# A change to a kernel

A Trainium2 kernel in raw Bass for eight cores. Each change is traced through the code before it is run; then its result is given, and at the end why.

## The inputs

From the reference program:

~~~python
D_MODEL = 1024
BATCH = 1
SEQ = 512
DEPTH = 1
GDN_HEADS = 4
GDN_DK = 64
GDN_DV = 64
GDN_CONV = 4
GDN_CHUNK = 64
MOBA_HEADS = 4
MOBA_HD = 64
MOBA_BLOCK = 256
MOBA_TOPK = 3
MOBA_QCHUNK = 32
MLA_HEADS = 4
MLA_Q_LORA = 192
MLA_KV_LORA = 128
MLA_NOPE = 64
MLA_ROPE = 32
MLA_V = 64
MLA_QBLOCK = 128
ROPE_THETA = 10000.0
S5_GROUP = 16
S5_GROUPS = 16
S5_WIDTH = S5_GROUP * S5_GROUPS
S5_STATE = 64
D_FF = 2816
FFN_CONV = 3
EPS = 1e-6
GDN_W = GDN_HEADS * GDN_DV
MOBA_W = MOBA_HEADS * MOBA_HD
MLA_W = MLA_HEADS * MLA_V
D_MIX = GDN_W + MOBA_W + MLA_W + S5_WIDTH
SPLITS = (GDN_HEADS * GDN_DK, GDN_HEADS * GDN_DK, GDN_W, GDN_W, GDN_HEADS, GDN_HEADS,
          MOBA_W, MOBA_W, MOBA_W,
          MLA_Q_LORA, MLA_KV_LORA, MLA_ROPE,
          S5_WIDTH)
N_IN = sum(SPLITS)
kernel_name = 'hymba_style_hybrid_trunk'
~~~

The reference program's inputs, by name, type and shape, before any split over the cores:

~~~text
x: float32 [1, 512, 1024]
norm1_g: float32 [1, 1024]
w_in: float32 [1, 1024, 2408]
gdn_conv_w: float32 [1, 4, 768]
gdn_a_log: float32 [1, 4]
gdn_dt_bias: float32 [1, 4]
gdn_norm_g: float32 [1, 64]
mla_q_norm_g: float32 [1, 192]
mla_w_uq: float32 [1, 192, 384]
mla_kv_norm_g: float32 [1, 128]
mla_w_ukv: float32 [1, 128, 512]
s5_lam_re: float32 [1, 16, 64]
s5_lam_im: float32 [1, 16, 64]
s5_b_re: float32 [1, 16, 64, 16]
s5_b_im: float32 [1, 16, 64, 16]
s5_c_re: float32 [1, 16, 16, 64]
s5_c_im: float32 [1, 16, 16, 64]
s5_d: float32 [1, 16, 16]
s5_log_dt: float32 [1, 16]
s5_glu_w: float32 [1, 256, 256]
s5_glu_b: float32 [1, 256]
w_out: float32 [1, 1024, 1024]
norm2_g: float32 [1, 1024]
ffn_w_up: float32 [1, 1024, 5632]
ffn_conv_w: float32 [1, 3, 5632]
ffn_w_down: float32 [1, 2816, 1024]
final_norm_g: float32 [1024]
~~~

## The kernel

This version passes the check below. Parts that the changes do not touch are left out, as marked.

~~~python
import math
from contextlib import ExitStack
import numpy as np
import concourse.bass as bass
from concourse import mybir
F32 = mybir.dt.float32
BF16 = mybir.dt.bfloat16
ALU = mybir.AluOpType
ACT = mybir.ActivationFunctionType
AX = mybir.AxisListType
CORES = 8
RING = 3
STRIP = 64
P = 128
L = 512
OWN = L // CORES
HALO = 2
WIN = OWN + HALO
W0 = L - WIN
PAD = WIN
D = 1024
KD = D // P
H = 4
HD = 64
PAIRS = H // 2
CH = 64
NCH = L // CH
QC = 2
QT = QC * CH
CONV = 4
QW = QT + CONV
LEVELS = 6
QLORA, KVLORA, ROPE, MLA_QK = 192, 128, 32, 96
G, GW, NS = 16, 16, 64
ST = G * NS // P
PROBS = 3
BLK = 4
DFF = 2816
JF = DFF // P
UPG = JF // 2
EPS = 1e-6
BIG = 1e30
ROUND = 1.5 * 2.0 ** 23
TWO_PI = (6.28125, 1.9350051879882812e-3, 3.0199159819567529e-7)
A_Q, A_K, A_V, A_Z, A_A, A_B, M_Q, M_K, M_V, C_Q, C_KV, C_KR, S_U = (
    0, 256, 512, 768, 1024, 1028, 1032, 1288, 1544, 1800, 1992, 2120, 2152)
MIX_ORDER = [6, 7, 2, 3, 4, 5, 0, 1]
FILL = ["bt", "lt0", "lt1", "lt2", "lt3", "uA", "uB", "z 0", "mk0", "z 1", "mk1", "su", "cq", "horner 0", "bu 0",
        "css", "zm", "bu 1", "kvss", "cqn 0", "scan 0", "mlaq", "mlak0", "mlak1", "y 0", "gelu 0",
        "mlavA", "mlavB", "glu 0", "glu 1", "score 0", "score 1", "diag 0", "score 2", "diag 1"]
LEAD = 0
PACE = (0.0, 0.114, 0.339, 0.424, 0.552, 0.625, 0.714, 0.803, 1.0)
CONSTS = [("ident", P), ("zeros", HALO), ("istack", CH), ("blockones", P), ("dmask", CH), ("level", LEVELS * CH),
          ("selbc", 2 * P), ("seltok", 16), ("scanmask", L), ("steps", P), ("ropec", L), ("ropes", L), ("bmask", 2),
          ("mask", L)]
CO, _at = {}, 0
for _n, _w in CONSTS:
    CO[_n] = _at
    _at += _w
CONST_COLS = _at
VECS = [("n1", KD), ("n2", KD), ("conv", CONV * 6), ("qn", 2), ("kvn", 1), ("glub", 2), ("sd", 2), ("gn", 1), ("lre", ST),
        ("lim", ST), ("ldt", ST), ("dtb", 1), ("alog", 1), ("sign", 1), ("taps", 3 * 2 * JF), ("b", 2 * ST * GW), ("c", 2 * ST * GW)]
VO, _at = {}, 0
for _n, _w in VECS:
    VO[_n] = _at
    _at += _w
VEC_COLS = _at
UNIT = 4 * D
IN_UNITS = 6
U_TOK, U_LATE = 2, 5
U_OUT0 = IN_UNITS
U_FFN0 = U_OUT0 + 2
DPU = 4
DOWNS = -(-JF // DPU)
FFN_ORDER = [("up", 0), ("up", 1)]
for _n in range(DOWNS):
    FFN_ORDER += [("up", _g) for _g in (2 * _n + 2, 2 * _n + 3) if _g < UPG] + [("down", _n)]
UNITS = U_FFN0 + len(FFN_ORDER)
WARM = 3
WUQ, WUKV, WGLU = 2 * D, 3 * D, 3 * D + 512
def constants(core):
    c = np.zeros((P, CONST_COLS), np.float32)
    def put(name, a):
        c[:a.shape[0], CO[name]:CO[name] + a.shape[1]] = a
    r = np.arange(P)
    j, i = r[:, None] % CH, np.arange(CH)[None, :]
    put("ident", np.eye(P, dtype=np.float32))
    put("istack", (j == i).astype(np.float32))
    put("blockones", (r[:, None] // HD == r[None, :] // HD).astype(np.float32))
    put("dmask", np.where(i >= j, 0.0, -BIG).astype(np.float32))
    for l in range(LEVELS):
        s = 1 << l
        m = (j > i) & (i // (2 * s) == j // (2 * s)) & (i // s != j // s)
        c[:, CO["level"] + CH * l:CO["level"] + CH * (l + 1)] = m
    for p in range(PAIRS):
        for a in range(2):
            h = 2 * p + a
            for base in (0, 32):
                c[base + h, CO["selbc"] + P * p + HD * a:CO["selbc"] + P * p + HD * (a + 1)] = 1.0
            for q in range(4):
                c[32 * q + h, CO["seltok"] + 8 * a + 2 * q + p] = 1.0
    put("scanmask", np.broadcast_to((np.arange(L) % CH != 0).astype(np.float32), (P, L)))
    put("steps", np.broadcast_to(np.arange(P, 0, -1).astype(np.float32), (P, P)))
    start = OWN * (core + 1) - L
    freq = np.float32(10000.0) ** (-np.arange(0, ROPE, 2, dtype=np.float32) / np.float32(ROPE))
    ang = np.maximum(np.arange(start, start + L), 0).astype(np.float32)[None, :] * freq.astype(np.float32)[:, None]
    cos, sin = np.cos(ang).astype(np.float32), np.sin(ang).astype(np.float32)
    put("ropec", np.tile(np.concatenate([cos, cos]), (4, 1)))
    put("ropes", np.tile(np.concatenate([-sin, sin]), (4, 1)))
    put("bmask", (r[:, None] // NS == np.arange(2)[None, :]).astype(np.float32))
    key, query = np.arange(L)[None, :], (W0 + np.arange(WIN))[:, None]
    real = (key + start >= 0) | (query + start < 0)
    put("mask", np.where((key <= query) & real, 0.0, -BIG).astype(np.float32))
    return c
def vectors(a):
    v = np.zeros((P, VEC_COLS), np.float32)
    def put(name, arr, row=0, col=0):
        v[row:row + arr.shape[0], VO[name] + col:VO[name] + col + arr.shape[1]] = arr
# ... lines 119 to 126 left out
    put("gn", np.tile(a["gdn_norm_g"][0][:, None], (2, 1)))
# ... lines 128 to 133 left out
    put("sign", -np.ones((H, 1), np.float32), row=96)
    put("taps", a["ffn_conv_w"][0].reshape(3 * 2 * JF, P).T)
    for r, name in enumerate(("s5_b_re", "s5_b_im")):
        b = a[name][0].reshape(ST, 2, NS, GW).transpose(1, 2, 0, 3).reshape(P, ST * GW)
        put("b", b, col=ST * GW * r)
    for r, name in enumerate(("s5_c_re", "s5_c_im")):
        b = a[name][0].reshape(ST, 2, GW, NS).transpose(1, 3, 0, 2).reshape(P, ST * GW)
        put("c", b, col=ST * GW * r)
    return v
def weight_units(a):
    w_in, u = a["w_in"][0], np.zeros((UNITS, P, UNIT), np.float32)
    def cols(at, n, width=P):
        t = np.zeros((KD, P, width), np.float32)
        t[:, :, :n] = w_in[:, at:at + n].reshape(KD, P, n)
        return t.transpose(1, 0, 2).reshape(P, KD * width)
# ... lines 149 to 155 left out
    both = np.concatenate([w_in[:, M_V:M_V + 256], w_in[:, S_U:S_U + 256]], 1)
    u[U_TOK] = both.reshape(KD, P, 512).transpose(1, 0, 2).reshape(P, UNIT)
    u[3] = np.concatenate(half(M_K) + half(S_U), 1)
    u[4] = np.concatenate(half(A_Z) + half(M_Q), 1)
# ... lines 160 to 169 left out
    for n in range(2):
        u[U_OUT0 + n] = out[4 * n:4 * n + 4].transpose(1, 0, 2).reshape(P, UNIT)
    up = a["ffn_w_up"][0].reshape(KD, P, 2, UPG, 256)
    up = up.transpose(3, 1, 0, 2, 4).reshape(UPG, P, UNIT)
    down = np.zeros((DPU * DOWNS, P, D), np.float32)
    down[:JF] = a["ffn_w_down"][0].reshape(JF, P, D)
    down = down.reshape(-1, DPU, P, D).transpose(0, 2, 1, 3).reshape(-1, P, UNIT)
    for i, (part, n) in enumerate(FFN_ORDER):
        u[U_FFN0 + i] = (up if part == "up" else down)[n]
    return u
_INS = ["x", "norm1_g", "w_in", "gdn_conv_w", "gdn_a_log", "gdn_dt_bias", "gdn_norm_g", "mla_q_norm_g",
# ... lines 181 to 183 left out
def hybrid_core(nc, a):
    ctx = ExitStack()
    with ctx:
        def sb(name, shape, dt=F32):
            return ctx.enter_context(nc.sbuf_tensor(name, shape, dt))
        def sem(name):
            return ctx.enter_context(nc.semaphore(name))
        def sems(name):
            return [sem(f"{name}{p}") for p in range(PAIRS)]
        const = sb("const", [P, CONST_COLS])
        vec = sb("vec", [P, VEC_COLS])
        ring = sb("ring", [P, RING, UNIT])
        hT = sb("hT", [P, KD, PAD + L])
        rstd = sb("rstd", [P, L])
# ... lines 198 to 211 left out
        GDN = 4 * 2 * L + 3 * L + 2 * 2 * QT
# ... lines 213 to 228 left out
        BC = 2 * ST * 2 * GW
# ... lines 230 to 250 left out
        conv = [magz[:].rearrange("p s t -> p (s t)")[:, 4 * OWN * b:4 * OWN * b + 4 * OWN].rearrange("p (m t) -> p m t", m=4)
                for b in range(2)]
        g_all = gkv[:].rearrange("p j t -> p (j t)")[:, 0:JF * OWN].rearrange("p (j t) -> p j t", j=JF)
        rstd_row = gate[:, 0, :]
        def frame(k, first=0, n=L):
            return hT[:, k, PAD + first:PAD + first + n]
        blocks_of, stack_of = [], []
        for p in range(PAIRS):
# ... lines 259 to 265 left out
            BLOCKED = at
# ... lines 267 to 274 left out
            s["vnew"] = gk[p][:, 2 * QT:3 * QT].rearrange("p (c v) -> p c v", c=QC)
            blocks_of.append(b)
            stack_of.append(s)
        k0_raw = stack_of[0]["U"].rearrange("p c i -> p (c i)")
        rA, rB = (mov[0:4].rearrange("p b n -> p (b n)")[:, L * n:L * n + L] for n in range(2))
        gate_arg, gate_log = (mov[0:100].rearrange("p b n -> p (b n)")[64:100, L * n:L * n + L] for n in range(2))
        rC, rD = (utok[0:4].rearrange("p b n -> p (b n)")[:, L * n:L * n + L] for n in range(2))
        squares = s5buf[:, 0:KD * L].rearrange("p (k t) -> p k t", k=KD)
        power = s5buf[:, 0:S5T].rearrange("p (r s t) -> p r s t", r=2, s=ST)
        tmp = s5buf[:, S5T:S5T + 4 * ST * WIN]
        prod = tmp.rearrange("p (m s t) -> p m s t", m=4, s=ST)
        zprod = tmp[:, 0:4 * L].rearrange("p (m s b c) -> p m s b c", m=4, s=ST // 2, b=BLK)
        rotated = s5buf[:, 0:2 * ST * WIN].rearrange("p (r n) -> p r n", r=2)
        apart = s5buf[:, 2 * ST * WIN:3 * ST * WIN].rearrange("p (f m t) -> p f m t", f=2, m=4)
        rot4 = rotated.rearrange("p r (s t) -> p r s t", s=ST)
        late = hT[:].rearrange("p k t -> p (k t)")
        k96 = late[0:MLA_QK, 0:H * L].rearrange("p (h t) -> p h t", h=H)
        mlav = late[:, H * L:H * L + D].rearrange("p (b n) -> p b n", b=BLK)
        prob = [late[0:WIN, H * L + D + L * b:H * L + D + L * b + L] for b in range(PROBS)]
        ropet = utok[:].rearrange("p b n -> p (b n)").rearrange("p (m t) -> p m t", m=2)
        x2T = utok[:].rearrange("p b n -> p (b n)")[:, 0:KD * WIN].rearrange("p (k t) -> p k t", k=KD)
        junk = mov[:].rearrange("p b n -> p (b n)")
        x2_squares = junk[:, 0:KD * WIN].rearrange("p (k t) -> p k t", k=KD)
        gain = rstd
        y_sb = gkv[:].rearrange("p j t -> p (j t)")[:, JF * OWN:JF * OWN + L]
        slots = [[ring[:, r, :]] for r in range(RING)] + [[late[:, 0:UNIT]], [rot[:], s5w[:, 0:2 * D]]]
        slots += [[arena[:, UNIT * n:UNIT * n + UNIT]] for n in range(4)]
        S_FRAME, S_S5, S_GDN, S_S5BUF = RING, RING + 1, RING + 2, RING + 5
        FFN_SLOTS = [S_S5, S_S5BUF, U_LATE % RING, S_GDN, S_GDN + 1, S_GDN + 2, S_FRAME, U_OUT0 % RING,
                     (U_OUT0 + 1) % RING]
        ps = ctx.enter_context(nc.psum_tensor("ps", [P, 8 * L], F32))
        def bank(b, n=L, at=0):
            return ps[:, b * L + at:b * L + at + n]
        both_parts = ps[:, 4 * L:8 * L].rearrange("p (h q c a i) -> p h q c a i", h=2, q=PAIRS, c=NCH // 2, a=2)
        beta_k = utok[:].rearrange("p b n -> p (b n)").rearrange("p (c a i) -> p c a i", c=NCH, a=2)
        YT = ps[0:CH, 2 * L:4 * L].rearrange("p (c n) -> p c n", c=NCH)
        WB = ps[:, 2 * L:4 * L]
        s_x = [sem(f"frame_loaded{k}") for k in range(KD)]
        s_const, s_vec, s_win, s_gain, s_store = (sem(n) for n in (
            "constants_loaded", "vectors_loaded", "window_loaded", "gain_loaded", "stored"))
        slot_loaded = [sem(f"weights_loaded{s}") for s in range(RING + 6)]
        first_loaded = [sem(f"first_tile_loaded{m}") for m in range(3)]
        tile_done = sem("tile_in_psum")
        side_done, side_used = ({n: sem(f"{n}_{what}") for n in ("qss", "tok")} for what in ("in_psum", "used"))
        tile_used = [sem(f"tile_used{b}") for b in range(2)]
        act_step, dve_step, pool_step = sem("scalar_step"), sem("vector_step"), sem("pool_step")
        cleared, identity_set, blocks_clear, pad_clear, masks16 = (sem(n) for n in (
            "constants_set", "identity_set", "blocks_cleared", "pad_cleared", "bf16_masks_ready"))
        s_n1, sq_ready, sq_added, gained, raw_used, rms_ps, rstd_ready, h_ready, k0_conv = (sem(n) for n in (
            "gain1_loaded", "squares", "squares_added", "frame_times_gain", "unnormed_used", "square_sums", "rstd_ready",
            "h_ready", "k0_convolved"))
        conv0, silu_done, row_act, row_dve = (sem(n) for n in (
            "conv_first_tap", "silu_done", "rows_by_scalar", "rows_by_vector"))
        qsq, q_ready = sem("q_squares"), sem("q_normed")
        pre_ps, pre_act, pre_dve, late_ps, late_act, late_dve = (sems(n) for n in (
            "operands_in_psum", "operands_by_scalar", "operands_by_vector", "outputs_in_psum", "outputs_by_scalar",
            "outputs_by_vector"))
        K_NORMED, DECAY_ARG, BETA_K, LT_DONE, KW_KD_DONE, ATT_DONE, BETA_V = range(1, 8)
        K_SUMS, GAMMA, BETA, KK, KQ, V_TOKENS = range(1, 7)
        K_SQUARES, K_FACTOR, G_LAST, G_EXP, K_HALF, K_BLOCKS, DECAY = range(1, 8)
        U_W, W_T, TRANSITIONS, W_STATE, O_PS, O_T = range(1, 7)
        U_DONE, W_DONE, WT_DONE, PT_DONE, O_SQUARES, O_FACTOR = range(1, 7)
        V_NEW, O_SUMS, O_HALF, O_NORMED, MIXED = range(1, 6)
        GATE_LOGS, GAMMAS, LAST_LESS_GAMMA, BETA_DECAY = range(1, 5)
        qd_ready, vbd_ready, m1_ps, m1_ready, x_ready, yt_ps, invT_ready, m2_ps, kv_ps, state_ready = (sems(n) for n in (
            "qd_blocks", "v_blocks", "m1_ps", "m1_ready", "inverse", "inverse_transposed", "inverse_blocks", "m2_ps",
            "state_ps", "state_ready"))
        z_ready = sem("z_silu_ready")
        (s5_act, s5_dve, mag_ready, rot_ready, power_ready, bbd_ready, ct_ready, z_ps, z_used, zred_ready,
         bu_ps, rot_prod, rot_sum, apart_ready, unrot, xs_ready, y_ps, yd_ready, gelu_ready, glu_ps, glu_sig, s5mix,
         magz_ready) = (sem(n) for n in (
            "s5_by_scalar", "s5_by_vector", "decay_powers", "rotations", "powers", "b_blocks", "c_blocks",
            "block_states_ps", "block_states_used", "block_states", "bu_ps", "rotated_products",
            "rotated_sums", "inputs_apart", "unrotated_products", "states_ready", "y_ps", "y_plus_d", "gelu", "glu_ps",
            "glu_gate", "s5_mixed", "scan_decay"))
        (cq_fac, kv_fac, cq_ready, kv_ready, q_copied, krot, kcopy) = (
            sem(n) for n in ("cq_factor", "ckv_factor", "cq_normed", "ckv_normed", "mla_q_copied", "rope_key",
                             "rope_key_copied"))
        sc_ps, sc_max, p_exp, diag_ready, pT_ps, pT_ready, pv_done, attmix = (sem(n) for n in (
            "scores", "scores_max", "prob_exp", "norm_diagonal", "prob_transposed", "probT_ready", "pv_done",
            "attention_mixed"))
        out_done, x2_ready, x2_sq, h2_ready = (sem(n) for n in ("out_product", "x2_ready", "x2_squares", "h2_ready"))
        up_done, up_scaled, up_tap, up_mid, up_conv, up_silu, g_ready, row_ps, row_ready, down_done = (
            sem(n) for n in ("up_in_psum", "up_scaled", "up_first_tap", "up_second_tap", "up_conv_done", "up_silu", "g_ready",
                             "norm_row_ps", "norm_row_ready", "down_done"))
        x3_sq, x3_sum, x3_fac, y_ready = (sem(n) for n in ("x3_squares", "x3_sums", "x3_factor", "out_ready"))
        def C(name, w=None, lo=0, hi=P, off=0):
            return const[lo:hi, CO[name] + off:CO[name] + off + (w or dict(CONSTS)[name])]
        def V(name, col=0, n=1, lo=0, hi=P):
            return vec[lo:hi, VO[name] + col:VO[name] + col + n]
        ident, istack = C("ident"), C("istack")
        S = lambda k: s5p[:, k, :]
        def blocks(t, c):
            return t[:, c].rearrange("p a i -> p (a i)")
        def flat(t):
            return t.rearrange("p c i -> p (c i)")
        def half(t, e):
            return t[HD * e:HD * e + HD]
        def ps3(b, n=NCH, at=0):
            return bank(b, n * CH, at).rearrange("p (c i) -> p c i", c=n)
        PARTS = {n: 8 for n in ("misc", "k0", "v0", "k1", "v1", "ckv", "mk0", "mk1", "mvA", "mvB", "uA", "uB")}
        PARTS.update(q=2, su=2, zm=4, cq=2)
        SUB = {"misc": (0, 0), "k0": (0, 1), "v0": (0, 2), "k1": (0, 3), "v1": (1, 0), "q": (1, 1), "ckv": (1, 3),
               "mk0": (3, 0), "mk1": (3, 1), "su": (3, 2), "zm": (4, 0), "cq": (5, 0)}
        SILU = ["k0", "v0", "q", "k1", "v1"]
        SIDE = {"qss": 2, "tok": 3}
        def done(name):
            return (side_done[name], 1) if name in SIDE else (tile_done, TN[name] + 1)
        def used(name):
            return (side_used[name], 1) if name in SIDE else (tile_used[TN[name] % 2], TN[name] // 2 + 1)
        def tile_bank(name):
            return SIDE[name] if name in SIDE else TN[name] % 2
        slot_of = [u % RING if u < U_FFN0 else FFN_SLOTS[(u - U_FFN0) % len(FFN_SLOTS)] for u in range(UNITS)]
        turn = [slot_of[:u + 1].count(slot_of[u]) for u in range(UNITS)]
        def loaded(u):
            return slot_loaded[slot_of[u]], 16 * len(slots[slot_of[u]]) * turn[u]
        def slot(u):
            return slots[slot_of[u]][0]
        def weights_at(u, at, n):
            pieces = slots[slot_of[u]]
            piece, at = divmod(at, UNIT // len(pieces))
            return pieces[piece][:, at:at + n]
        def tile(name):
            return [("proj", (name, i)) for i in range(PARTS.get(name, 1))] + [("evac", name)]
        def steps(plan):
            out = []
            for name in plan:
                out += [(name.split()[0], int(name.split()[1]))] if " " in name else tile(name)
            return out
        def chain(p):
            levels = [(s, (p, l)) for l in range(1, LEVELS) for s in ("m1", "m2")]
            return ([("gkk", p), ("gkq", p), ("gv", p), ("m1", (p, 0))] + levels + [("yt", p), ("guw", p), ("gpt", p)]
                    + [("rec", (p, c)) for c in range(NCH - 1)] + [("gws", p), ("gfin", p), ("gout", p), ("gfac", p), ("gouT", p)])
        def woven(main, fill):
            out, n = [], 0
            for m, step in enumerate(main):
                out.append(step)
                part, rest = divmod((m + 1) / len(main) * (len(PACE) - 1), 1)
                part = int(part)
                share = PACE[part] + rest * (PACE[min(part + 1, len(PACE) - 1)] - PACE[part])
                upto = round(len(fill) * share)
                out += fill[n:upto]
                n = upto
            return out
        def side_by_side(first, second):
            out = []
            for m in range(max(len(first), len(second))):
                out += first[m:m + 1] + second[m:m + 1]
            return out
        ORDER = [("rms", 0)] + tile("misc")[:8] + [("s5coef", 0), ("rmssum", 0), ("evac", "misc"), ("norm", 0), ("rows", 0)]
        ORDER += tile("k0") + [("rows", 1)] + tile("v0") + [("rows", 2), ("s5tab", 0)] + tile("q")
        ORDER += [("rows", 3), ("silu", "k0"), ("silu", "v0"), ("silu", "q"), ("identity", 0)] + tile("k1") + tile("tok")
        ORDER += [("s5bar", 0)] + tile("v1")[:4] + [("gnorm", 0)] + tile("v1")[4:6] + tile("qss")[:1] + tile("v1")[6:]
# ... lines 428 to 448 left out
        OUTS = [arg for step, arg in ORDER if step == "out"]
        TILES = [arg for step, arg in ORDER if step == "evac" and arg not in SIDE]
        TN = {n: i for i, n in enumerate(TILES)}
        UNIT_FREE = {0: [done("k1")], 1: [done("ckv")], 2: [done("uB")], 3: [done("su")], 4: [done("zm")],
                     5: [done("mlavB"), (glu_ps, 2)]}
        for n in range(2):
            UNIT_FREE[U_OUT0 + n] = [(out_done, max(i + 1 + (i == KD - 1) for i, k in enumerate(OUTS) if k // 4 == n))]
        for i, (part, n) in enumerate(FFN_ORDER):
            UNIT_FREE[U_FFN0 + i] = [(up_done if part == "up" else down_done, n + 1)]
        def slot_free(u):
            if turn[u] > 1:
                return UNIT_FREE[max(v for v in range(u) if slot_of[v] == slot_of[u])]
            first = {S_FRAME: [(pv_done, 2 * H)], S_S5: [(y_ps, 1)], S_S5BUF: [(y_ps, 1)]}
            first.update({S_GDN + n: [(late_dve[p], MIXED) for p in range(PAIRS)] for n in range(3)})
            return first.get(slot_of[u], [])
        def head_of(u):
            return u // H, u % H
        SCALE = (HD ** -0.5, MLA_QK ** -0.5)
        wide_free = {}
        last = None
        count = [0, 0]
        for step, arg in ORDER:
            key = (step, arg)
            if step == "m1" and arg[1] or step == "yt":
                p = arg if step == "yt" else arg[0]
                wide_free[key] = last
                count[p] += 2
                last = (invT_ready[p], count[p])
            elif step == "guw":
                wide_free[key] = last
                last = (late_act[arg], W_DONE)
            elif step == "gpt":
                wide_free[key] = last
                last = (late_act[arg], PT_DONE)
        block = ctx.enter_context(nc.Block())
        @block.sync
        def _(sp):
            sp.dma_start(n1[:], a["vectors"][:, 0:KD]).then_inc(s_n1, 16)
            for k in range(KD):
                sp.dma_start(frame(k), a["frame"][k]).then_inc(s_x[k], 16)
                if k == 0:
                    sp.dma_start(slot(0)[:, 0:D], a["weights"][0][:, 0:D]).then_inc(first_loaded[0], 16)
            sp.dma_start(vec[:], a["vectors"]).then_inc(s_vec, 16)
            for m in range(1, 3):
                sp.dma_start(slot(0)[:, D * m:D * m + D], a["weights"][0][:, D * m:D * m + D]).then_inc(first_loaded[m], 16)
            sp.dma_start(const[:], a["constants"]).then_inc(s_const, 16)
            sp.dma_start(slot(0)[:, 3 * D:], a["weights"][0][:, 3 * D:]).then_inc(loaded(0)[0], 16)
            for u in range(1, UNITS):
                for s, n in slot_free(u):
                    sp.wait_ge(s, n)
                if u == U_FFN0:
                    sp.wait_ge(krot, 1)
                    sp.dma_start(x2T.rearrange("p k t -> p (k t)"), a["window"]).then_inc(s_win, 16)
                pieces = slots[slot_of[u]]
                n = UNIT // len(pieces)
                for i, piece in enumerate(pieces):
                    m = n if u < UNITS - 1 else min(n, D * (JF - DPU * (DOWNS - 1)) - n * i)
                    if m > 0:
                        sp.dma_start(piece[:, 0:m], a["weights"][u][:, n * i:n * i + m]).then_inc(loaded(u)[0], 16)
                if u == U_FFN0 + len(FFN_SLOTS):
                    sp.wait_ge(kv_ready, 1)
                    for hf in range(2):
                        sp.dma_start(gain[OWN * hf:OWN * hf + OWN, :],
                                     a["gain"][:, L * hf:L * hf + L].broadcast_to([OWN, L])).then_inc(s_gain, 16)
            sp.wait_ge(y_ready, 1)
            for hf in range(2):
                sp.dma_start(a["out"][:, L * hf:L * hf + L], y_sb[OWN * hf:OWN * hf + OWN, :]).then_inc(s_store, 16)
            sp.wait_ge(s_store, 32)
        @block.tensor
        def _(pe):
            def mm(out, lhsT, rhs, start=True, stop=True):
                return pe.matmul(out, lhsT, rhs, start=start, stop=stop)
            def strips(out, lhsT, rhs, start=True, stop=True):
                for at in range(0, lhsT.shape[-1], STRIP):
                    ins = mm(out[at:at + STRIP], lhsT[:, at:at + STRIP], rhs, start, stop)
                return ins
            def weights_of(name):
                if name in ("misc", "k0", "v0"):
                    pe.wait_ge(first_loaded[SUB[name][1]], 16)
                elif name in SUB:
                    pe.wait_ge(*loaded(SUB[name][0]))
                elif name in ("mvA", "mvB", "uA", "uB"):
                    pe.wait_ge(*loaded(U_TOK))
            def project(name, i):
                b, ins = tile_bank(name), None
                if i == 0:
                    weights_of(name)
                    if name not in SIDE and TN[name] >= 2:
                        pe.wait_ge(*used(TILES[TN[name] - 2]))
                if name in ("misc", "k0", "v0", "k1", "v1", "ckv", "mk0", "mk1"):
                    u, sub = SUB[name]
                    if name == "misc":
                        pe.wait_ge(gained, i + 1)
                    if name == "v0":
                        pe.wait_ge(h_ready, i + 1)
                    ins = mm(bank(b), slot(u)[:, D * sub + P * i:D * sub + P * i + P], frame(i), i == 0, i == KD - 1)
                    if name == "k0" and i < KD - 1:
                        ins.then_inc(raw_used, 1)
                elif name in ("mvA", "mvB", "uA", "uB"):
# ... lines 548 to 551 left out
                    for k in (k0, k0 + 1):
                        ins = mm(bank(b, 256, 256 * (m % 2)), frame(k, first, P),
                                 slot(U_TOK)[:, 512 * k + col:512 * k + col + 256], k == 0, k == KD - 1)
                elif name in ("q", "su", "zm", "cq"):
                    u, sub = SUB[name]
                    n, m_rows = (QW, P) if name == "q" else (WIN, QLORA - P if name == "cq" and i else P)
                    for k in range(KD):
                        w = slot(u)[:, D * (sub + i) + P * k:D * (sub + i) + P * k + m_rows]
                        ins = strips(bank(b, n, n * i)[0:m_rows], w, frame(k, L - n, n), k == 0, k == KD - 1)
                elif name == "qss":
# ... lines 562 to 588 left out
                elif name == "mlaq":
                    pe.wait_ge(cq_ready, 2)
                    for m in range(4):
                        w = slot(U_LATE)[:, WUQ + P * m:WUQ + P * m + P]
                        w1 = slot(U_LATE)[0:64, WUQ + 512 + P * m:WUQ + 512 + P * m + P]
                        strips(bank(b, WIN, WIN * m), w, cq[:, 0], True, False)
                        ins = strips(bank(b, WIN, WIN * m), w1, cq[0:64, 1], False, True)
                elif name in ("mlak0", "mlak1"):
                    pe.wait_ge(kv_ready, 1)
                    m = WUKV + P * int(name[-1])
                    ins = mm(bank(b), slot(U_LATE)[:, m:m + P], ckv[:])
                else:
                    for m in range(2):
                        t = 2 * (name == "mlavB") + m
                        ins = mm(bank(b, 256, 256 * m), ckv[:, P * t:P * t + P],
                                 slot(U_LATE)[:, WUKV + 256:WUKV + 512])
                if i == PARTS.get(name, 1) - 1:
                    ins.then_inc(done(name)[0], 1)
            def inverse_transposed(p, l, key):
                s = stack_of[p]
                pe.wait_ge(x_ready[p], l + 1)
                if wide_free[key]:
                    pe.wait_ge(*wide_free[key])
                for c in range(NCH):
                    ins = pe.transpose(YT[:, c, :], s["X"][:, c], ident)
                ins.then_inc(yt_ps[p], 1)
            def col(p, c, w=CH, at=0):
                return bank(4 + p, w, at + w * c)
            mixed = {6: (s5mix, 1), 7: (s5mix, 2), 0: (late_dve[0], MIXED), 1: (late_dve[1], MIXED)}
            mixed.update({2 + pr: (attmix, pr + 1) for pr in range(4)})
            for step, arg in ORDER:
# ... lines 620 to 777 left out
                elif step == "glu" and arg == 0:
                    pe.wait_ge(gelu_ready, 2)
                    pe.wait_ge(*loaded(U_LATE))
                    for f in range(2):
                        w = slot(U_LATE)[:, WGLU + P * f:WGLU + P * f + P]
                        w1 = slot(U_LATE)[:, WGLU + 256 + P * f:WGLU + 256 + P * f + P]
                        strips(bank(7, WIN, WIN * f), w, su[:, 0], True, False)
                        strips(bank(7, WIN, WIN * f), w1, su[:, 1], False, True).then_inc(glu_ps, 1)
                elif step == "out":
# ... lines 787 to 789 left out
                    pe.wait_ge(*mixed[k])
                    pe.wait_ge(*loaded(U_OUT0 + arg // 4))
                    for m in range(KD):
                        w = slot(U_OUT0 + arg // 4)[:, D * (arg % 4) + P * m:D * (arg % 4) + P * m + P]
                        ins = strips(bank(2 + m // 4, WIN, WIN * (m % 4)), w, mix[:, k],
                                     arg == OUTS[0] and m % 4 == 0, arg == OUTS[-1] and m % 4 == 3)
# ... lines 796 to 814 left out
                    if m == 0:
                        r = slice(HD * (h % 2), HD * (h % 2) + HD)
                        q_, k_ = moq[r, h // 2], mok[r, h // 2]
                    else:
                        q_, k_ = q96[:, h], k96[:, h]
                    mm(bank(6 + u % 2)[0:WIN], q_, k_, True, False)
                    mm(bank(6 + u % 2)[0:WIN], ident16[:], mask16[:], False, True).then_inc(sc_ps, 1)
                elif step == "pt":
                    u = arg
                    pe.wait_ge(diag_ready, u + 1)
                    if u == 0:
                        pe.wait_ge(*used(TILES[-2]))
                        pe.wait_ge(*used(TILES[-1]))
                    else:
                        pe.wait_ge(pT_ready, u)
                    for k in range(BLK):
                        ins = strips(bank(0, WIN, WIN * k), prob[u % PROBS][:, P * k:P * k + P], diag[:, u % PROBS])
                    ins.then_inc(pT_ps, 1)
                elif step == "pv":
                    u = arg
                    m, h = head_of(u)
                    e, pr = h % 2, u // 2
                    pe.wait_ge(pT_ready, u + 1)
                    if u == 0:
                        pe.wait_ge(*used("mvB"))
                    if u == H:
                        pe.wait_ge(*used("mlavB"))
                    if pr and e == 0:
                        pe.wait_ge(attmix, pr)
                    v_ = mov if m == 0 else mlav
                    out = bank(1, WIN)[HD * e:HD * e + HD]
                    for k in range(BLK):
                        ins = mm(out, v_[:, k, HD * h:HD * h + HD], probT[:, u % 2, k], k == 0, k == BLK - 1)
                    ins.then_inc(pv_done, 1)
            pe.wait_ge(h2_ready, 2)
            def up_group(g, u):
                pe.wait_ge(*loaded(u))
                if g == 1:
                    pe.wait_ge(x2_sq, 1)
                    for k in range(KD):
                        ins = mm(bank(6, WIN), ones[:], x2_squares[:, k], k == 0, k == KD - 1)
                    ins.then_inc(row_ps, 1)
                if g >= 2:
                    pe.wait_ge(up_scaled, g - 1)
                for m in range(4):
                    for k in range(KD):
                        ins = strips(bank(4 + g % 2, WIN, WIN * m), weights_at(u, L * k + P * m, P), h2T[:, k],
                                     k == 0, k == KD - 1)
                ins.then_inc(up_done, 1)
            def halves(lhsT, rhs, start, stop):
                for hf in range(2):
                    ins = mm(bank(0)[OWN * hf:OWN * hf + OWN], lhsT, rhs[hf], start, stop)
                return ins
            def down_part(n, u):
                pe.wait_ge(*loaded(u))
                if n == 0:
                    for k in range(4):
                        for hf in range(2):
                            mm(bank(0, P, P * k)[OWN * hf:OWN * hf + OWN], x2T[:, 4 * hf + k, HALO:WIN], ident, k == 0, False)
                for j in range(DPU * n, min(DPU * n + DPU, JF)):
                    if j % 2 == 0:
                        pe.wait_ge(g_ready, j // 2 + 1)
                    ins = halves(g_all[:, j], [weights_at(u, D * (j % DPU) + L * hf, L) for hf in range(2)], False,
                                 j == JF - 1)
                ins.then_inc(down_done, 1)
            for i, (part, n) in enumerate(FFN_ORDER):
                (up_group if part == "up" else down_part)(n, U_FFN0 + i)
            pe.wait_ge(x3_sq, 1)
            for hf in range(2):
                ins = mm(bank(1, 1)[OWN * hf:OWN * hf + OWN], istack, stat[:, 2:3])
            ins.then_inc(x3_sum, 1)
        @block.scalar
        def _(act):
            chain_n = [0]
            def link(ins):
                chain_n[0] += 1
                ins.then_inc(act_step, 1)
                act.wait_ge(act_step, chain_n[0])
            def use_ln_exp():
                act.preload_act_table_set("natural_log_exp_and_others")
            use_ln_exp()
            act.wait_ge(cleared, 5)
            def inverse_blocks(p):
                for e in range(2):
                    act.activation(half(blocks_of[p]["Y"], e)[:, :, e, :], YT[:, :, CH * e:CH * e + CH],
                                   ACT.Copy).then_inc(invT_ready[p], 1)
            conv_n, mask_done = 0, False
            for step, arg in ORDER:
                if step == "s5coef":
                    act.wait_ge(s_vec, 16)
                    act.activation(S(2), V("ldt", n=ST), ACT.Exp).then_inc(s5_act, 1)
                    act.wait_ge(s5_dve, 1)
                    act.activation(S(9), S(3), ACT.Exp).then_inc(s5_act, 1)
# ... lines 908 to 1128 left out
            def tile_of(g, m):
                return m // 2 * JF + 2 * g + m % 2
            for g in range(UPG):
                act.wait_ge(up_scaled, g + 1)
                if g >= 2:
                    act.wait_ge(g_ready, g - 1)
                for m in range(4):
                    act.activation(conv[g % 2][:, m], up_sb[g % 2][:, m, HALO:WIN], ACT.Copy,
                                   scale=V("taps", 2 * 2 * JF + tile_of(g, m))).then_inc(up_tap, 1)
                act.wait_ge(up_conv, 4 * g + 2)
                act.activation(conv[g % 2][:, 0:2], conv[g % 2][:, 0:2], ACT.Silu).then_inc(up_silu, 1)
            use_ln_exp()
            act.wait_ge(down_done, DOWNS)
            act.activation(junk[:, 0:L], bank(0), ACT.Square, accum_out=stat[:, 2:3]).then_inc(x3_sq, 1)
            act.wait_ge(x3_sum, 1)
# ... lines 1144 to 1146 left out
        def _(dve):
            chain_n = [0]
            def link(ins):
                chain_n[0] += 1
                ins.then_inc(dve_step, 1)
                dve.wait_ge(dve_step, chain_n[0])
            def taps(dst, b, at, col, name):
                for tap, back in ((2, 1), (1, 2), (0, 3)):
                    n = dst.shape[1]
                    skip = max(0, back - at)
                    src = k0_raw[:, 0:n - skip] if name == "k0" else bank(b, n - skip, at + skip - back)
                    ins = dve.scalar_tensor_tensor(dst[:, skip:], src,
                                                   V("conv", 6 * tap + col), dst[:, skip:], ALU.mult, ALU.add)
                    if back < 3:
                        link(ins)
                return ins
            def tokc(q, p, e=None):
                v = tok[:] if e is None else tok[64 * e:64 * e + 64]
                return v[:, :, q, p:p + 1].broadcast_to([P if e is None else 64, NCH, CH])
            conv_n = 0
            for step, arg in ORDER:
                if step == "s5coef":
                    dve.wait_ge(s_vec, 16)
                    dve.tensor_scalar(S(0), V("lre", n=ST), -1e-4, None, ALU.min)
                    link(dve.tensor_copy(S(1), V("lim", n=ST)))
                    dve.wait_ge(s5_act, 1)
# ... lines 1173 to 1177 left out
                    for part in TWO_PI:
                        link(dve.scalar_tensor_tensor(S(6), S(5), -part, src, ALU.mult, ALU.add))
                        src = S(6)
                    link(dve.tensor_scalar(S(6), S(6), math.pi, -math.pi, ALU.min, ALU.max))
                    link(dve.scalar_tensor_tensor(S(16), S(6), -1.0, S(6), ALU.mult, ALU.max))
                    dve.tensor_scalar(S(16), S(16), -1.0, math.pi / 2, ALU.mult, ALU.add).then_inc(s5_dve, 1)
# ... lines 1184 to 1289 left out
                elif step == "gates":
# ... lines 1291 to 1298 left out
                    dve.scalar_tensor_tensor(s["DT"], s["DT"], 0.0, C("dmask").unsqueeze(1).broadcast_to([P, NCH, CH]),
                                             ALU.min, ALU.add).then_inc(pre_dve[p], 1)
                    dve.wait_ge(pre_dve[p], K_NORMED)
                    dve.wait_ge(pre_ps[p], BETA)
# ... lines 1303 to 1383 left out
                elif step == "z":
# ... lines 1385 to 1387 left out
                    mine = slice(ST // 2 * arg, ST // 2 * arg + ST // 2)
                    for m, (zi, bi) in enumerate(((0, 0), (1, 1), (0, 1), (1, 0))):
                        z = bank(6 + zi).rearrange("p (s b c) -> p s b c", s=ST // 2, b=BLK)
                        coef = bbd[:, bi, mine].rearrange("p s g c -> p s (g c)").unsqueeze(2).broadcast_to(
# ... lines 1392 to 1398 left out
                elif step == "bu":
# ... lines 1400 to 1403 left out
                    bu = [bank(6 + r, ST // 2 * WIN).rearrange("p (s t) -> p s t", t=WIN) for r in range(2)]
                    for m, (r, t) in enumerate(((0, rotc), (1, rots), (0, rots), (1, rotc))):
                        ins = dve.tensor_tensor(prod[:, m, mine], bu[r], t[:, mine, 0:WIN], ALU.mult)
                    ins.then_inc(rot_prod, 1)
                elif step == "scan":
# ... lines 1409 to 1413 left out
                    link(ins)
                    for m, (r, t) in enumerate(((0, rotc), (1, rots), (0, rots), (1, rotc))):
                        ins = dve.tensor_tensor(prod[:, m], rot4[:, r], t[:, :, 0:WIN], ALU.mult)
                    ins.then_inc(unrot, 1)
# ... lines 1418 to 1459 left out
            for g in range(UPG):
# ... lines 1461 to 1464 left out
                for tap, tap_sem, out_sem in ((1, up_tap, up_mid), (0, up_mid, up_conv)):
                    for m in range(4):
                        dve.wait_ge(tap_sem, 4 * g + (4 if tap else m + 1))
                        t = conv[g % 2][:, m]
                        dve.scalar_tensor_tensor(t, up_sb[g % 2][:, m, tap:tap + OWN],
                                                 V("taps", 2 * JF * tap + m // 2 * JF + 2 * g + m % 2), t, ALU.mult,
                                                 ALU.add).then_inc(out_sem, 1)
                dve.wait_ge(up_conv, 4 * g + 4)
# ... lines 1473 to 1481 left out
            def link(ins):
                chain_n[0] += 1
                ins.then_inc(pool_step, 1)
                pool.wait_ge(pool_step, chain_n[0])
            def copy(out, src):
                return pool.tensor_scalar(out, src, 1.0, 0.0, ALU.mult, ALU.add)
# ... lines 1488 to 1595 left out
def kernel(**inputs):
# ... lines 1597 to 1600 left out
    nc = _bacc.Bacc("TRN2", target_bir_lowering=False, num_devices=1)
    shared = {"weights": weight_units(a), "vectors": vectors(a), "gain": _np.ascontiguousarray(a["final_norm_g"][None, :])}
    x = _np.concatenate([_np.zeros((L - OWN, D), _np.float32), a["x"][0]])
    maps = []
    for core in range(CORES):
        frame = x[OWN * core:OWN * core + L]
        maps.append(dict(shared, frame=_np.ascontiguousarray(frame.T.reshape(KD, P, L)),
                         window=_np.ascontiguousarray(frame[W0:].T.reshape(KD, P, WIN).transpose(1, 0, 2).reshape(P, KD * WIN)),
                         constants=constants(core)))
    aps = {n: nc.dram_tensor(n, arr.shape, F32, kind="ExternalInput").ap() for n, arr in maps[0].items()}
    aps["out"] = nc.dram_tensor("out", (OWN, D), F32, kind="ExternalOutput").ap()
# ... lines 1612 to 1615 left out
~~~

## The check

Each version is built for the chip and then run in the instruction-level simulator with its race detector on. The run must end, and the outputs must be finite and agree with the reference within bounds. A version can fail by a data race, a semaphore race, a deadlock, NaN or inf, wrong values, a read of memory that it has not written, or a refusal by the build. The simulator fills memory that was never written with NaN and refuses most reads of bytes that still belong to an earlier tile.

## Change 1, to the kernel above

~~~diff
--- before.py
+++ after.py
@@ -77,6 +77,8 @@
     FFN_ORDER += [("up", _g) for _g in (2 * _n + 2, 2 * _n + 3) if _g < UPG] + [("down", _n)]
 UNITS = U_FFN0 + len(FFN_ORDER)
 WARM = 3
+PART = D
+AHEAD = 2
 WUQ, WUKV, WGLU = 2 * D, 3 * D, 3 * D + 512
 def constants(core):
     c = np.zeros((P, CONST_COLS), np.float32)
@@ -386,8 +388,9 @@
             return SIDE[name] if name in SIDE else TN[name] % 2
         slot_of = [u % RING if u < U_FFN0 else FFN_SLOTS[(u - U_FFN0) % len(FFN_SLOTS)] for u in range(UNITS)]
         turn = [slot_of[:u + 1].count(slot_of[u]) for u in range(UNITS)]
+        transfers = [1 if u < U_FFN0 else UNIT // PART if u < UNITS - 1 else JF - DPU * (DOWNS - 1) for u in range(UNITS)]
         def loaded(u):
-            return slot_loaded[slot_of[u]], 16 * len(slots[slot_of[u]]) * turn[u]
+            return slot_loaded[slot_of[u]], 16 * sum(transfers[v] for v in range(u + 1) if slot_of[v] == slot_of[u])
         def slot(u):
             return slots[slot_of[u]][0]
         def weights_at(u, at, n):
@@ -493,18 +496,22 @@
                 sp.dma_start(slot(0)[:, D * m:D * m + D], a["weights"][0][:, D * m:D * m + D]).then_inc(first_loaded[m], 16)
             sp.dma_start(const[:], a["constants"]).then_inc(s_const, 16)
             sp.dma_start(slot(0)[:, 3 * D:], a["weights"][0][:, 3 * D:]).then_inc(loaded(0)[0], 16)
+            sent = []
             for u in range(1, UNITS):
                 for s, n in slot_free(u):
                     sp.wait_ge(s, n)
                 if u == U_FFN0:
                     sp.wait_ge(krot, 1)
                     sp.dma_start(x2T.rearrange("p k t -> p (k t)"), a["window"]).then_inc(s_win, 16)
-                pieces = slots[slot_of[u]]
-                n = UNIT // len(pieces)
-                for i, piece in enumerate(pieces):
-                    m = n if u < UNITS - 1 else min(n, D * (JF - DPU * (DOWNS - 1)) - n * i)
-                    if m > 0:
-                        sp.dma_start(piece[:, 0:m], a["weights"][u][:, n * i:n * i + m]).then_inc(loaded(u)[0], 16)
+                if u < U_FFN0:
+                    sp.dma_start(slot(u), a["weights"][u]).then_inc(loaded(u)[0], 16)
+                    continue
+                landed, whole = loaded(u)
+                for n in range(transfers[u]):
+                    if len(sent) >= AHEAD:
+                        sp.wait_ge(*sent[-AHEAD])
+                    sp.dma_start(weights_at(u, PART * n, PART), a["weights"][u][:, PART * n:PART * n + PART]).then_inc(landed, 16)
+                    sent.append((landed, whole - 16 * (transfers[u] - 1 - n)))
                 if u == U_FFN0 + len(FFN_SLOTS):
                     sp.wait_ge(kv_ready, 1)
                     for hf in range(2):
~~~

### Trace

1. The hunks in order.
 - Constants: `PART = D` (1024) and `AHEAD = 2`.
 - `transfers` is new: DMAs per weight unit. `loaded(u)` now sums `transfers` over the units of one slot, instead of `len(slots[...]) * turn[u]`. It touches the semaphores `slot_loaded[0..8]`.
 - Sync queue: units below `U_FFN0` go as one DMA into `slot(u)`. Later units go as pieces of 1024 columns through `weights_at`. Before each piece `sp.wait_ge(*sent[-AHEAD])` paces the queue on `slot_loaded`. The window and gain DMAs keep their places.

2. The unit and slot tables. `JF` = 22, `UPG` = 11, `DOWNS` = 6, so `FFN_ORDER` holds 17 entries, `U_FFN0` = 8 and `UNITS` = 25. Units 0 to 7 use slots 0,1,2,0,1,2,0,1. `FFN_SLOTS` is [4, 8, 2, 5, 6, 7, 3, 0, 1]. Units 8 to 16 take these, units 17 to 23 take 4, 8, 2, 5, 6, 7, 3, and unit 24 takes slot 0. `transfers` is 1 for units 0 to 7, 4 for 8 to 23, and `JF - DPU * (DOWNS - 1)` = 22 - 20 = 2 for unit 24.

3. Do the thresholds equal what is incremented? Slot 0: unit 0 gives 16 (only the `3 * D:` piece uses `loaded(0)[0]`), unit 3 gives 32, unit 6 gives 48, unit 15 gives 48 + 64 = 112, unit 24 gives 112 + 32 = 144. Slot 4: unit 8 gives 64, unit 17 gives 128. Slot 2: units 2, 5, 10, 19 give 16, 32, 96, 160. Each unit's number of DMAs matches `transfers[u]`, so every consumer's wait on `loaded(u)` is for the full total. These counts agree.

4. Do the pieces land at the right bytes? For slot 4, `weights_at` divides by 4096 // 2 = 2048: n = 0 gives piece 0 at 0, n = 1 piece 0 at 1024, n = 2 piece 1 at 0, n = 3 piece 1 at 1024. None straddles. For one-piece slots the offset is 1024n, ending at 4096. Unit 24 loads 0:2048. `down_part(5)` reads j = 20 and 21, hence columns 0 to 2047. All bytes read are loaded.

5. Is `slot(u)` whole for the early units? It is `slots[slot_of[u]][0]` with slots 0 to 2, each a single `ring[:, r, :]` of 4096 columns. Same DMA as before. The `continue` skips the loop over pieces and the gain block, whose condition is u = 17, out of reach for u < 8. Closed.

6. Could the pacing wait hang? `sent[-2]` always names a DMA already issued on this queue, and its target counts only DMAs issued up to that one. No engine needs to act for that DMA to land, so no cycle arises. The `slot_free` waits remain, before the first piece of each unit, so the overwriting of slots is ordered as it was. The window DMA still follows `krot`, and the gain DMAs still follow `kv_ready`.

7. What exactly does the pacing wait observe? Each entry is `(landed, whole - 16 * (transfers[u] - 1 - n))`. Unit 8: `landed` = `slot_loaded[4]`, `whole` = 64, so the entries are 16, 32, 48, 64. Trip n = 0: `sent` is empty, issue p0. Trip n = 1: length 1, issue p1 with no wait. Trip n = 2: wait for `slot_loaded[4]` >= 16, meant for p0. At this moment p0 and p1 are both in flight and both increment `slot_loaded[4]`.

8. Can p1 meet the wait meant for p0? Each piece spans 128 partitions, so it spreads over 16 DMA engines, each adding 1. The Trainium skill, page "DMA: Bandwidth & Descriptors", states that completion is not FIFO per issuing engine. It also says that with two DMAs in flight on one semaphore, the early engines of the later one can fill the count before the earlier has landed. With p0 done on 12 engines and p1 done on 4, the count is 16 and p0 has not landed. The wait at 16 can therefore be met by different increments.

9. Is it closed later in the sequence? Trip n = 3: wait for 32, meant for p1, with p2 in flight on the same semaphore. Unit 9, n = 0: wait for `slot_loaded[4]` >= 48, meant for p2, while p3 may be in flight on that semaphore. Unit 9, n = 1: wait for `slot_loaded[4]` >= 64, unambiguous because the total needs every DMA. Middle, unit 15 (slot 0, whole 112): n = 2 waits for 64, with the pieces counting to 64 and 80 both outstanding. Last, unit 24: n = 0 waits on slot 3's partial total of unit 23, n = 1 on its full total. The ambiguous wait thus recurs in every four-piece unit.

10. Does the earlier code hold such a wait? In the printed lines, the first tiles have `first_loaded[m]` each, the frames have `s_x[k]` each, and the two-piece slot is waited on only at its whole total. `s_store` is waited on at 32, the whole. Partial totals with two DMAs outstanding on one semaphore appear only with this change.

11. Does the ambiguity corrupt data? The new wait guards only the issue of another piece at disjoint columns. PE waits for the whole total before reading, and slot reuse waits on `up_done`, `down_done` and the like, which follow that whole total. So values and memory order stay sound. The defect is in the semaphore protocol alone: a partial-count wait that increments of two unordered DMAs can satisfy.

12. Operand legality: the new DMAs are plain F32 copies with unit last step, 128 rows and 4 KiB runs, well under the descriptor limit. No SBUF space or semaphore is added. The left-out lines of `kernel`, `project` and `weight_units` do not bear on this wait.

13. Weighing: totals, offsets, slot reuse and progress all hold. The one fault is the wait at 16 before the third piece of unit 8, with two DMAs in flight on `slot_loaded[4]`, met on the first FFN unit. The detector checks for a wait that different increments can meet, so a semaphore race is the likely first failure. A pass would need the detector to treat DMAs of one queue as completing in order.

Verdict before the run: it fails with a semaphore race (chance of passing: 24 in 100).

### Result

The version failed with a semaphore race.

~~~text
SemaphoreRace: SP (I-85) waits for semaphore $117 weights_loaded4 >= 16, which can be met by SP (I-82) (incremented it to 16) and also by SP (I-83) (incremented it to 32): on hardware the wait may pass after either.
~~~

## Trying a fix

Steps 7 to 9 found this fault. The message's SP (I-85) is the wait for `weights_loaded4` >= 16 before unit 8's third piece; I-82 and I-83 are its first and second pieces. A repair must give pieces in flight separate counts. One semaphore per piece position keeps `AHEAD`; the tensor queue then waits for each position.

~~~diff
--- before.py
+++ after.py
@@ -315,5 +315,6 @@
         s_const, s_vec, s_win, s_gain, s_store = (sem(n) for n in (
             "constants_loaded", "vectors_loaded", "window_loaded", "gain_loaded", "stored"))
-        slot_loaded = [sem(f"weights_loaded{s}") for s in range(RING + 6)]
+        slot_loaded = [sem(f"weights_loaded{s}") for s in range(RING)]
+        piece_loaded = [sem(f"piece_loaded{n}") for n in range(UNIT // PART)]
         first_loaded = [sem(f"first_tile_loaded{m}") for m in range(3)]
         tile_done = sem("tile_in_psum")
@@ -392,4 +393,6 @@
         def loaded(u):
             return slot_loaded[slot_of[u]], 16 * sum(transfers[v] for v in range(u + 1) if slot_of[v] == slot_of[u])
+        def pieces_loaded(u):
+            return [(piece_loaded[n], 16 * (u - U_FFN0 + 1)) for n in range(transfers[u])]
         def slot(u):
             return slots[slot_of[u]][0]
@@ -507,10 +510,9 @@
                     sp.dma_start(slot(u), a["weights"][u]).then_inc(loaded(u)[0], 16)
                     continue
-                landed, whole = loaded(u)
-                for n in range(transfers[u]):
+                for n, (landed, count_to) in enumerate(pieces_loaded(u)):
                     if len(sent) >= AHEAD:
                         sp.wait_ge(*sent[-AHEAD])
                     sp.dma_start(weights_at(u, PART * n, PART), a["weights"][u][:, PART * n:PART * n + PART]).then_inc(landed, 16)
-                    sent.append((landed, whole - 16 * (transfers[u] - 1 - n)))
+                    sent.append((landed, count_to))
                 if u == U_FFN0 + len(FFN_SLOTS):
                     sp.wait_ge(kv_ready, 1)
@@ -856,5 +858,6 @@
             pe.wait_ge(h2_ready, 2)
             def up_group(g, u):
-                pe.wait_ge(*loaded(u))
+                for s, n in pieces_loaded(u):
+                    pe.wait_ge(s, n)
                 if g == 1:
                     pe.wait_ge(x2_sq, 1)
@@ -874,5 +877,6 @@
                 return ins
             def down_part(n, u):
-                pe.wait_ge(*loaded(u))
+                for landed, count_to in pieces_loaded(u):
+                    pe.wait_ge(landed, count_to)
                 if n == 0:
                     for k in range(4):
~~~

A piece position is reused four pieces later, after the Sync queue has waited for its previous use, so no outstanding increment can fill an earlier count. The tensor waits cover every piece, and the last unit needs only two. Slot reuse keeps its waits. Two fewer semaphores are allocated, while a count climbs to 272. The remaining risks are a left-out use of the removed slot semaphores and an unrelated fault that the first one hid; both look small. Chance of passing: 88 in 100.

The patched version passed the check.

The pass confirms that the ambiguous wait is gone and that no second fault shows in this check; the patched version was not run on a chip. The patch cures the fault and keeps the 1024-column pieces and `AHEAD = 2`. It gives up the per-slot counts for FFN units; the tensor queue takes those units in the order in which they are loaded, so one rising count per position serves them all. Separate semaphores are not the only possible repair, although the try says that a repair must give separate counts: a wait for the total of every piece issued so far (`AHEAD = 1`) would be unambiguous too, but it would leave only one piece in flight. That form was not tried. Dropping six of the `slot_loaded` semaphores was not needed for the cure, nor tested alone.

## Why change 1 failed

The rule that decides the case is in the message and in the Trainium skill, page "DMA: Bandwidth & Descriptors": completion is not FIFO per issuing engine, so two DMAs in flight on one semaphore can fill each other's count. Before the change, FFN loads were waited on at a slot's whole total alone.

On a chip the early wait would only issue another piece sooner, into disjoint columns. PE still waited for the whole total, which needs every piece. The code therefore shows no wrong data; only the pacing is lost (not run on a chip).

The trace in hindsight. The forecast before the run was right, by the real cause. Steps 7 and 8 decided it, and they hold.

The failing run settles step 13's doubt whether the detector takes DMAs of one queue as completing in order: it does not. The patched version keeps the pacing distance and the piece size and passes once the pieces in flight count on different semaphores, which bears the cause out. Step 11's finding that data stay sound rests on the code and was not run on a chip.

To carry over. When several DMAs count on one semaphore, as when one transfer is split, check every wait on a partial total. If a later DMA's increments are ordered neither after the wait nor after the increments that the wait counts, the wait does not identify the earlier DMA, even on the same queue.
